# A change to a kernel

A Trainium2 kernel in raw Bass. Each change is traced through the code before it is run; then its result is given, and at the end why.

## The inputs

From the reference program:

~~~python
D_MODEL = 1024
BATCH = 1
SEQ = 512
DEPTH = 4
N_MIXERS = 4
EPS = 1e-6
D_FF = 2816
FFN_CONV = 3
D_RNN = 1280
LRU_BLOCKS = 10
LRU_BLK = D_RNN // LRU_BLOCKS
LRU_CONV = 4
LRU_C = 8.0
D_INNER = 2 * D_MODEL
SSD_HEAD_DIM = 64
SSD_HEADS = D_INNER // SSD_HEAD_DIM
SSD_GROUPS = 4
SSD_HPG = SSD_HEADS // SSD_GROUPS
SSD_STATE = 128
SSD_CONV = 4
SSD_CHUNK = 128
SSD_GN = SSD_GROUPS * SSD_STATE
SSD_CONV_DIM = D_INNER + 2 * SSD_GN
SSD_IN = D_INNER + SSD_CONV_DIM + SSD_HEADS
SWA_HEAD_DIM = 64
SWA_Q_HEADS = D_MODEL // SWA_HEAD_DIM
SWA_KV_HEADS = 4
SWA_GQA = SWA_Q_HEADS // SWA_KV_HEADS
SWA_IN = (SWA_Q_HEADS + 2 * SWA_KV_HEADS) * SWA_HEAD_DIM
WINDOW = 128
SWA_BLOCK = 128
ROPE_THETA = 500000.0
ROT_DIM = SWA_HEAD_DIM // 4
HGRN_EXPAND = 128
HGRN_HEADS = D_MODEL // HGRN_EXPAND
HGRN_DK = HGRN_EXPAND
HGRN_DV = D_MODEL // HGRN_HEADS
HGRN_FD = HGRN_HEADS * HGRN_DK
HGRN_IN = 2 * HGRN_FD + 2 * D_MODEL
HGRN_CHUNK = 64
N_LRU = (DEPTH + 3) // 4
~~~

The reference program's inputs, by name, type and shape:

~~~text
x: float32 [1, 512, 1024]
mix_norm: float32 [4, 1024]
ffn_norm: float32 [4, 1024]
ffn_w_up: float32 [4, 1024, 5632]
ffn_conv_w: float32 [4, 3, 5632]
ffn_conv_b: float32 [4, 5632]
ffn_w_down: float32 [4, 2816, 1024]
lru_w_in: float32 [1, 1024, 2560]
lru_conv_w: float32 [1, 4, 1280]
lru_conv_b: float32 [1, 1280]
lru_w_gate: float32 [1, 10, 128, 256]
lru_b_gate: float32 [1, 10, 256]
lru_lambda: float32 [1, 1280]
lru_w_out: float32 [1, 1280, 1024]
ssd_w_in: float32 [1, 1024, 5152]
ssd_conv_w: float32 [1, 4, 3072]
ssd_conv_b: float32 [1, 3072]
ssd_dt_bias: float32 [1, 32]
ssd_a_log: float32 [1, 32]
ssd_d: float32 [1, 32]
ssd_norm: float32 [1, 2048]
ssd_w_out: float32 [1, 2048, 1024]
swa_w_in: float32 [1, 1024, 1536]
swa_q_norm: float32 [1, 64]
swa_k_norm: float32 [1, 64]
swa_sinks: float32 [1, 16]
swa_w_out: float32 [1, 1024, 1024]
hgrn_w_in: float32 [1, 1024, 4096]
hgrn_norm: float32 [1, 128]
hgrn_w_out: float32 [1, 1024, 1024]
hgrn_lower_bounds: float32 [4, 1024]
~~~

## The kernel

This version passes the check below. Parts that the changes do not touch are left out, as marked.

~~~python
from contextlib import ExitStack
import numpy as np
import concourse.bass as bass
from concourse import mybir
ALU = mybir.AluOpType
ACT = mybir.ActivationFunctionType
AX = mybir.AxisListType
F32 = mybir.dt.float32
BF16 = mybir.dt.bfloat16
F32R = mybir.dt.float32r
I32 = mybir.dt.int32
P = 128
S = 512
D = 1024
DT = D // P
DEPTH = 4
EPS = 1e-6
FF_T = 2816 // P
LRU_T = 1280 // P
LRU_C = 8.0
SSD_T = 2048 // P
SSD_G = 4
SSD_TG = SSD_T // SSD_G
# ... lines 24 to 26 left out
HG_H = 8
RING = 4
PANEL = DT * P
PIECE = 2 * P
# ... lines 31 to 40 stand in the diff
def out_words(job):
    words = {out_panel(job, o, i): (k1 - k0) * P for o in range(DT) for i, (k0, k1) in enumerate(OUT_PARTS[job])}
    return [words[i] for i in range(len(words))]
MIXER_IN = (("lru", 2 * LRU_T), ("ssd", 1 + 10 * SSD_G), ("swa", 12), ("hgrn", 4 * HG_H))
# ... lines 45 to 50 left out
PARAMS = {}
def _columns():
    at = 0
# ... lines 54 to 66 left out
def _constants():
    at = 0
# ... lines 69 to 75 left out
class Core:
    def __init__(self, nc, ctx, dram):
# ... lines 78 to 83 left out
        self.w1 = sb("w_big", [P, RING, PANEL], F32R)
        self.w2 = sb("w_rest", [P, RING, PANEL], BF16)
        self.x1 = sb("x_big", [P, DT, S], F32R)
        self.x2 = sb("x_rest", [P, DT, S], BF16)
        self.rstd = sb("rstd", [P, S])
        self.factor = sb("inner_factor", [P, S])
        self.sq = sb("x_sq", [P, 2, S])
        self.sqsum = sb("x_sqsum", [P, S])
        self.par = sb("params", [P, NPARAM])
        self.shifted_gain = sb("shifted_gain", [P, 2 * DEPTH * DT])
        self.con = sb("consts", [P, NCONST])
        base = self._at
        self.y1 = sb("y_big", [P, SSD_T, S], F32R)
        self.y2 = sb("y_rest", [P, SSD_T, S], BF16)
        self.arena_at = self._at
# ... lines 99 to 106 stand in the diff
        self.ffn_raw = sb("ffn_raw", [P, 2, 2, S + 2])
        self.ffn_silu = sb("ffn_silu_out", [P, 2, S])
        self.ps = ctx.enter_context(nc.psum_tensor("psum", [P, 8, S], F32))
        self._sems = {}
        self.rounded, self.pads = 0, 0
        self.panel0, self.tile0, self.bank0, self.count, p, t, bank = {}, {}, {}, {}, 0, 0, 0
        for name, sizes in ORDER:
            tiles = DT if name in OUT_PARTS else len(sizes)
            if name == "swa_out":
                bank = 2
            self.panel0[name], self.tile0[name], self.bank0[name] = p, t, bank
            self.count[name] = len(sizes)
            p, t, bank = p + len(sizes), t + tiles, (bank + tiles) % 4
    def sb(self, name, shape, dt=F32):
        size = int(np.prod(shape[1:])) * (2 if dt == BF16 else 4)
# ... lines 122 to 129 stand in the diff
        return self._sems[name]
    def p(self, name, i=0):
        a, n = PARAMS[name]
        assert i < n if isinstance(i, int) else True
        return self.par[:, bass.ds(i + a, 1)]
# ... lines 135 to 139 left out
    def bank(self, job, i):
        return (self.bank0[job] + i) % 4
    def free(self, job, i):
        return self.tile0[job] + i + 1
    def evicted(self, job, i):
        return 4 + self.tile0[job] + i + 1
    def split(self, job, i):
        return self.panel0[job] + i + 1
    def used(self, job, i):
        return self.panel0[job] + i + 1
def weights_sync(sp, k, n):
# ... lines 151 to 156 stand in the diff
        n = k.rounded
        slot, lo, words = n % RING, PANEL // 2 if n == 0 else 0, PANELS[n][2]
        if n >= RING:
            act.wait_ge(k.s("panel_used"), n - RING + 1)
        act.wait_ge(k.s(f"panel_landed{slot}"), 16 * (n // RING + 1))
        act.activation(k.w1[:, slot, lo:words], k.w[:, slot, lo:words], ACT.Copy, scale=(SHIFT - 1) / SHIFT
                       ).then_inc(k.s("panel_big"), 1)
        k.rounded += 1
def round_ahead(act, k, job, i):
    round_until(act, k, k.panel0[job] + i + RING)
def weights_gpsimd(pool, k, n):
    slot, lo, words = n % RING, PANEL // 2 if n == 0 else 0, PANELS[n][2]
    pool.wait_ge(k.s("panel_big"), n + 2)
    for at in range(lo, words, PIECE):
# ... lines 171 to 188 stand in the diff
                   ).then_inc(k.s("panel_big"), 1)
def first_rest(dve, k):
    half = PANEL // 2
# ... lines 192 to 200 stand in the diff
    for q in range(k0, k1):
        if fresh is not None:
            pe.wait_ge(k.s("x_hi"), DT * fresh + q + 1)
        pe.matmul(out, k.w1[:, slot, q * m:(q + 1) * m], k.x1[:, q, :], start=q == 0, stop=False)
def in_rest(pe, k, job, i, k0=0, k1=DT, m=P, fresh=None, bank=None):
    slot = k.slot(job, i)
    out = k.ps[0:m, k.bank(job, i) if bank is None else bank, :]
    for q in range(k0, k1):
        if fresh is not None:
            pe.wait_ge(k.s("x_split"), DT * fresh + q + 1)
        mm = pe.matmul(out, k.w2[:, slot, q * m:(q + 1) * m], k.x2[:, q, :], start=False, stop=q == DT - 1)
    if k1 == DT:
        mm.then_inc(k.s("panel_used"), 1)
def in_tile(pe, k, job, i, k0=0, k1=DT, m=P, fresh=None, bank=None):
    in_big(pe, k, job, i, k0, k1, m, fresh, bank)
    pe.wait_ge(k.s("panel_split"), k.split(job, i))
    in_rest(pe, k, job, i, k0, k1, m, fresh, bank)
def in_begin(pe, k, job, i):
    pe.wait_ge(k.s("panel_big"), k.split(job, i) + 1)
    pe.wait_ge(k.s("banks_free"), k.free(job, i))
def out_steps(pe, k, job, o, k0, k1, y1, y2):
    out, kt = k.ps[:, k.bank(job, o), :], OUT_PARTS[job][-1][1]
    for part, (p0, p1) in enumerate(OUT_PARTS[job]):
# ... lines 224 to 241 left out
def gain(k, c, o, n=1):
    a = PARAMS["ffn_norm" if c % 2 else "mix_norm"][0] + DT * (c // 2) + o
    return k.par[:, a:a + n]
# ... lines 245 to 249 left out
def residual_scalar(act, k, c, job):
    for o in range(DT):
        at = DT * c + o
        if job is not None:
            last = out_panel(job, o, len(OUT_PARTS[job]) - 1)
            round_ahead(act, k, job, last - 1)
            act.wait_ge(k.s("banks_free"), k.evicted(job, o))
# ... lines 257 to 262 stand in the diff
            act.wait_ge(k.s("x_split"), DT * c + o - 1)
        act.activation(k.ps[:, 5 + o % 2, :], k.x[:, o, :], ACT.Identity, scale=gain(k, c, o)
                       ).then_inc(k.s("x_scaled"), 1)
        if o >= 3:
            act.wait_ge(k.s("sq_summed"), (DT - 1) * c + o - 2)
        act.activation(k.sq[:, o % 2, :] if o else k.ps[:, 7, :], k.x[:, o, :], ACT.Square
                       ).then_inc(k.s("x_squared"), 1)
# ... lines 270 to 284 stand in the diff
        return
    dve.wait_ge(k.s("x_squared"), DT * c + o + 1)
    if o > 1:
        dve.wait_ge(k.s("sq_summed"), (DT - 1) * c + o - 1)
    dve.tensor_tensor(k.ps[:, 7, :] if o < DT - 1 else k.sqsum[:, :], k.sq[:, o % 2, :], k.ps[:, 7, :], ALU.add
                      ).then_inc(k.s("sq_summed"), 1)
def split_x(dve, k, c, o):
    dve.wait_ge(k.s("x_hi"), DT * c + o + 1)
# ... lines 293 to 309 stand in the diff
        add_to_residual(dve, k, job, o)
        if c is not None:
            split_x(dve, k, c, o)
            sum_squares(dve, k, c, o)
def add_to_residual(dve, k, job, o):
    dve.wait_ge(k.s("panel_used"), k.used(job, out_panel(job, o, len(OUT_PARTS[job]) - 1)))
    x = k.x[:, o, :]
    dve.scalar_tensor_tensor(x, k.ps[:, k.bank(job, o), :], SHIFT, x, ALU.mult, ALU.add
                             ).then_inc(k.s("banks_free"), 1)
def inverse_root(act, k, out, mean, name, n, shift=1.0):
    act.activation(out, mean, ACT.Ln, bias=k.p("eps" if shift == 1.0 else "eps_shifted"), scale=shift ** -2
                   ).then_inc(k.s(name + "_log"), 1)
    act.wait_ge(k.s(name + "_log"), n)
    act.activation(out, out, ACT.Exp, scale=-0.5).then_inc(k.s(name), 1)
# ... lines 324 to 334 left out
def norm_tensor(pe, k, c):
    if c == 0:
        pe.wait_ge(k.s("consts_landed"), 16)
    pe.wait_ge(k.s("sq_summed"), (DT - 1) * (c + 1))
    pe.matmul(k.ps[:, 4, :], k.c("mean"), k.sqsum[:, :], start=True, stop=True
              ).then_inc(k.s("norm_summed"), 1)
class Chain:
    def __init__(self, eng, k, name):
        self.eng, self.k, self.name, self.n = eng, k, name, 0
    def __call__(self, ins):
        self.n += 1
        ins.then_inc(self.k.s(self.name), 1)
        self.eng.wait_ge(self.k.s(self.name), self.n)
class Arena:
    def __init__(self, k, at=0):
        self.k, self.at = k, at
    def take(self, *shape, dt=F32):
        n = int(np.prod(shape))
        words = n if dt != BF16 else (n + 1) // 2
        v = self.k.arena[:, self.at:self.at + words]
        self.at += words
        assert self.at <= self.k.arena.shape[1], self.at
        if dt != F32:
            v = v.bitcast(dt)
        if len(shape) == 1:
            return v
        names = "abcd"[:len(shape)]
        return v.rearrange("p (%s) -> p %s" % (" ".join(names), " ".join(names)),
                           **{n: s for n, s in zip(names, shape)})
# ... lines 364 to 368 left out
    job = f"up{l}"
    for i in range(2 * FF_T):
        in_begin(pe, k, job, i)
        in_tile(pe, k, job, i, fresh=None if i else 2 * l + 1)
        if i == 0:
            norm_tensor(pe, k, 2 * l + 1)
    job, early = f"dn{l}", OUT_EARLY[f"dn{l}"]
# ... lines 376 to 381 left out
def ffn_scalar(act, k, l):
    n, job = FF_T * l, f"up{l}"
    def biased(j, half, out, signal):
        act.wait_ge(k.s("banks_free"), k.evicted(job, up_panel(j, half)))
        act.activation(out, k.ffn_raw[:, j % 2, half, 2:], ACT.Identity,
                       bias=k.p("ffn_conv_b", j + (l * 2 * FF_T + half * FF_T)),
                       scale=k.p("ffn_conv_w", j + ((l * 3 + 2) * 2 * FF_T + half * FF_T))
                       ).then_inc(k.s(signal), 1)
    def high(j):
        act.wait_ge(k.s("ffn_gated"), n + j + 1)
        act.activation(k.g1[:, j, :], k.ps[:, lin_bank(j), :], ACT.Copy, scale=1 / SHIFT
                       ).then_inc(k.s("ffn_hi"), 1)
# ... lines 394 to 410 left out
def ffn_vector(dve, k, l):
# ... lines 412 to 415 left out
        job, i = f"up{l}", up_panel(j, half)
# ... lines 417 to 421 left out
        for tap in (1, 0):
# ... lines 423 to 427 left out
    def gate(j):
        out = k.ps[:, lin_bank(j), :]
        taps(j, 0, out, "ffn_lin_biased", "ffn_lin_tapped")
        dve.wait_ge(k.s("ffn_lin_tapped"), 2 * (n + j + 1))
        dve.wait_ge(k.s("ffn_silu"), n + j + 1)
        dve.tensor_tensor(out, out, k.ffn_silu[:, j % 2, :], ALU.mult).then_inc(k.s("ffn_gated"), 1)
    def rest(j):
        dve.wait_ge(k.s("ffn_hi"), n + j + 1)
        dve.scalar_tensor_tensor(k.g2[:, j, :], k.g1[:, j, :].bitcast(F32), 1 - SHIFT, k.ps[:, lin_bank(j), :],
                                 ALU.mult, ALU.add).then_inc(k.s("g_split"), 1)
    for j in range(FF_T):
# ... lines 439 to 443 left out
        if j:
            rest(j - 1)
    gate(FF_T - 1)
    rest(FF_T - 1)
# ... lines 448 to 457 stand in the diff
    chained(dve.tensor_tensor(z, e, z, ALU.mult))
    chained(dve.tensor_tensor(e, z, z, ALU.mult))
    chained(dve.tensor_scalar(size, e, 1.0 / 17, None, ALU.mult))
    for odd in (15, 13, 11, 9, 7, 5, 3):
        chained(dve.scalar_tensor_tensor(size, size, 1.0 / odd, e, ALU.add, ALU.mult))
    chained(dve.scalar_tensor_tensor(size, size, 1.0, z, ALU.add, ALU.mult))
    chained(dve.scalar_tensor_tensor(out, size, 2.0, out, ALU.mult, ALU.add))
# ... lines 465 to 653 stand in the diff
    def __init__(self, k):
        a = Arena(k)
        self.x = k.y.rearrange("p (g t) s -> p g t s", t=SSD_TG)
# ... lines 657 to 660 left out
        self.raw = a.take(2, S + 3)
# ... lines 662 to 675 left out
        self.dtx, self.size, self.e, self.q = (k.y[:, SSD_TG + n, :] for n in range(4))
# ... lines 677 to 682 left out
SSD_EARLY_ORDER = [(o, q) for o in range(SSD_EARLY) for q in range(SSD_T // 2)]
SSD_EARLY_ORDER += [(o, q) for o in range(SSD_EARLY) for q in range(SSD_T // 2, SSD_EARLY_K)]
def ssd_events():
    ev = [("dt", 0, 0)]
    last = None
    for g in range(SSD_G):
        for i in range(10):
# ... lines 690 to 701 left out
            last = (g, i)
# ... lines 703 to 722 left out
def ssd_tensor(pe, k):
    b = SsdBuffers(k)
    job = "ssd_in"
# ... lines 726 to 728 left out
        in_tile(pe, k, job, 0, m=SSD_ROWS, fresh=2)
# ... lines 730 to 740 left out
            out_steps(pe, k, "ssd_out", o, q, q + 1, k.y1, k.y2)
# ... lines 742 to 758 left out
        pe.wait_ge(k.s("banks_free"), k.evicted(job, ssd_tile(g, 5)))
# ... lines 760 to 786 left out
    def seg(g, r):
# ... lines 788 to 794 left out
        bank = 5 + r % 2
# ... lines 796 to 850 left out
def ssd_scalar(act, k):
# ... lines 852 to 866 left out
    def conv(g, i):
        act.wait_ge(k.s("ssd_raw"), 10 * g + i + 1)
        if i < 6:
            ch = ssd_channel(g, i)
            act.activation(ssd_conv(k, g, i), b.raw[:, i % 2, 3:], ACT.Identity, bias=k.p("ssd_conv_b", ch),
                           scale=k.p("ssd_conv_w", 3 * 24 + ch)).then_inc(k.s("ssd_biased"), 1)
# ... lines 873 to 894 left out
    def out(g, r):
        if r % 2:
# ... lines 897 to 900 left out
            act.activation(k.sq[:, t % 2, :], b.x[:, g, r // 2, :], ACT.Square,
                           scale=mean_scale(SSD_TG * P)).then_inc(k.s("ssd_sq"), 1)
# ... lines 903 to 910 left out
    def early(g, n):
        used = [at for at, (o, q) in enumerate(SSD_EARLY_ORDER) if q in (7, 15) and at < 3 * n]
# ... lines 913 to 919 left out
def ssd_vector(dve, k):
    b = SsdBuffers(k)
    job = "ssd_in"
    R = slice(0, SSD_ROWS)
    pad(dve, k, b.raw[:, :, 0:3])
    norm_vector(dve, k, 2)
    def dt(g, i):
# ... lines 927 to 930 left out
        dve.wait_ge(k.s("panel_used"), k.used(job, 0))
        dve.tensor_tensor(b.dtx[R], k.ps[R, k.bank(job, 0), :], k.rstd[R], ALU.mult
                          ).then_inc(k.s("banks_free"), 1)
        dve.wait_ge(k.s("banks_free"), k.evicted(job, 0))
# ... lines 935 to 941 stand in the diff
        chain(dve.tensor_tensor_scan(b.dtx[R], b.start[R], b.size[R], 0.0, ALU.mult, ALU.add))
        hi, mid = b.e[R].bitcast(BF16)[:, 0:S], b.e[R].bitcast(BF16)[:, S:2 * S]
        chain(dve.tensor_copy(hi, b.dtx[R]))
# ... lines 945 to 949 left out
        dve.tensor_scalar(b.ncs3[R], b.cs3[R], -1.0, None, ALU.mult).then_inc(k.s("ssd_cs"), 1)
# ... lines 951 to 960 left out
    def conv(g, i):
        dve.wait_ge(k.s("panel_used"), k.used(job, ssd_tile(g, i)))
        conv, ci = ssd_conv(k, g, i), 6 * g + i
# ... lines 964 to 971 left out
        for n, tap in enumerate((2, 1, 0)):
# ... lines 973 to 989 left out
    def states(g, part):
        def decay(c):
            dve.wait_ge(k.s("ssd_prev"), 5 * g + 2 * c - 1)
            dve.tensor_tensor(by_head(b.prev[:, c, :]), by_head(b.prev[:, c - 1, :]), heads_of(b.dec, c, g),
                              ALU.mult).then_inc(k.s("ssd_prev"), 1)
# ... lines 995 to 1039 left out
        dve.wait_ge(k.s("banks_free"), k.evicted(job, ssd_tile(g, 9)))
# ... lines 1041 to 1050 left out
    def finish(g, _):
# ... lines 1052 to 1061 left out
        def rest(t):
            n = SSD_TG * g + t
            dve.wait_ge(k.s("ssd_y_hi"), n + 1)
            dve.scalar_tensor_tensor(k.y2[:, n, :], k.y1[:, n, :].bitcast(F32), 1 - SHIFT, k.ps[:, finish_bank(t), :],
                                     ALU.mult, ALU.add).then_inc(k.s("ssd_y_split"), 1)
# ... lines 1067 to 1076 left out
HG_HALVES = 8
# ... lines 1078 to 1094 left out
HG_EARLY = [(HG_H * HG_HALVES + n, n // 3, n % 3 * 2, n % 3 * 2 + 2) for n in range(9)]
HG_EARLY += [(HG_H * HG_HALVES + 10, 3, a, a + 2) for a in (0, 2, 4)]
HG_EARLY += [(HG_H * HG_HALVES + 10, o, 6, HG_EARLY_K) for o in range(4)]
def hgrn_events():
    ev = []
    for slot in range((HG_H - 1) * HG_HALVES + HG_TAIL_AT + HG_TAIL):
        h, half = divmod(slot, HG_HALVES)
# ... lines 1102 to 1115 left out
    job = "hgrn_in"
    chunk = [slice(c * P, (c + 1) * P) for c in range(NC)]
    def half(h, i):
        n, part = 4 * h + i // 2, i % 2
# ... lines 1120 to 1125 left out
        _, o, k0, k1 = HG_EARLY[i]
        pe.wait_ge(k.s("hgrn_y_split"), k1)
        out_steps(pe, k, "hgrn_out", o, k0, k1, k.y1, k.y2)
# ... lines 1129 to 1186 left out
    job = "hgrn_in"
# ... lines 1188 to 1225 left out
    job = "hgrn_in"
# ... lines 1227 to 1245 left out
        which = i // 2
        n = 4 * h + which
        bank = k.bank(job, n)
# ... lines 1249 to 1256 left out
        dve.tensor_tensor(place, k.ps[:, bank, :], k.rstd[:, :], ALU.mult).then_inc(k.s("banks_free"), 1)
# ... lines 1258 to 1333 left out
        t, at = self.table, 0
# ... lines 1335 to 1337 left out
        self.raw = a.take(2, S)
# ... lines 1339 to 1344 left out
        self.mx, self.neg, self.sum, self.esink, self.inv = (a.take(2, 2, 2) for _ in range(5))
SWA_SCORE_AT = 12
SWA_EARLY = [(24, 0, 0, 2), (25, 0, 2, 4), (25, 1, 0, 2), (26, 1, 2, 4), (27, 0, 4, 5), (27, 1, 4, 5),
# ... lines 1348 to 1376 left out
    job = "swa_in"
# ... lines 1378 to 1380 left out
            pe.wait_ge(k.s("banks_free"), 4 + k.tile0[job] + max(i - 1, 0))
        half = DT // 2
# ... lines 1383 to 1386 left out
        _, o, k0, k1 = SWA_EARLY[i]
# ... lines 1388 to 1390 left out
        out_steps(pe, k, "swa_out", o, k0, k1, k.y1, k.y2)
# ... lines 1392 to 1462 left out
def swa_scalar(act, k):
    b = SwaBuffers(k)
    job = "swa_in"
# ... lines 1466 to 1493 left out
    def scale(t, m):
# ... lines 1495 to 1513 left out
def swa_vector(dve, k):
    b = SwaBuffers(k)
    job = "swa_in"
# ... lines 1517 to 1546 left out
    def score(t, m):
# ... lines 1548 to 1558 left out
        at = sink0 + 8 * (t // 4) + t % 4
# ... lines 1560 to 1565 left out
    def scale(t, m):
# ... lines 1567 to 1590 left out
def program(nc, dram, layers):
    with ExitStack() as ctx:
# ... lines 1593 to 1595 left out
        def _(sp):
            n, half = PARAMS["ffn_norm"][0], PANEL // 2
# ... lines 1598 to 1607 left out
            for j in (2, 3):
                sp.dma_start(k.w[:, j, 0:PANEL], dram["lru_in"][j]).then_inc(k.s(f"panel_landed{j}"), 16)
            sp.dma_start(LruBuffers(k).gate_w, dram["lru_gates"]).then_inc(k.s("lru_gate_landed"), 16)
            for n in range(RING, len(PANELS)):
                weights_sync(sp, k, n)
            for o in range(DT):
                sp.wait_ge(k.s("banks_free"), k.evicted(f"dn{layers[-1]}", o))
                sp.dma_start(dram["out"][:, o, :], k.x[:, o, :]).then_inc(k.s("out_stored"), 16)
            sp.wait_ge(k.s("out_stored"), 16 * DT)
        @block.gpsimd
# ... lines 1618 to 1625 stand in the diff
                MIX_TENSOR[l](pe, k)
                out_tensor(pe, k, f"{MIXER[l]}_out", f"{MIXER[l]}_y_split", OUT_BEGUN[l])
                ffn_tensor(pe, k, l)
        @block.scalar
        def _(act):
# ... lines 1631 to 1634 left out
            for l in layers:
                MIX_SCALAR[l](act, k)
                act.wait_ge(k.s("gains_shifted"), 2 * DEPTH)
# ... lines 1638 to 1642 left out
                    norm_scalar(act, k, 2 * l + 2)
        @block.vector
        def _(dve):
            dve.memset(k.rstd[:, :], 0.0).then_inc(k.s("banks_free"), 4)
# ... lines 1647 to 1655 stand in the diff
                ffn_vector(dve, k, l)
                residual_vector(dve, k, 2 * l + 2 if l != layers[-1] else None, f"dn{l}")
MIXER = ("lru", "ssd", "swa", "hgrn")
def panels(w, kt, groups):
    w = w.reshape(kt, P, -1)
    return np.stack([np.ascontiguousarray(w[:, :, g].transpose(1, 0, 2)).reshape(P, -1) for g in groups])
# ... lines 1662 to 1664 left out
    for part, (k0, k1) in enumerate(OUT_PARTS[job]):
# ... lines 1666 to 1669 left out
def span(*starts, width=P):
    return np.concatenate([np.arange(a, a + width) for a in starts])
def columns(v):
    return np.ascontiguousarray(np.asarray(v).reshape(-1, P).T)
def ssd_panels(w):
    x, B, C, dt = SSD_T * P, 2 * SSD_T * P, (2 * SSD_T + SSD_G) * P, (2 * SSD_T + 2 * SSD_G) * P
    first = panels(w, DT, [span(dt, dt, dt, width=SSD_DT)])
    first = np.pad(first, ((0, 0), (0, 0), (0, DT * P - first.shape[2])))
    groups = []
    for g in range(SSD_G):
        at = SSD_TG * P * g
# ... lines 1681 to 1686 left out
def swa_table():
# ... lines 1688 to 1704 left out
    half = (i[:, None] // 64 == i // 64) / 64
# ... lines 1706 to 1709 left out
    return np.stack(m, axis=1).astype(np.int32)
def layout(inputs):
    a = {n: np.asarray(v) for n, v in inputs.items()}
    out = {"x": a["x"][0].T.reshape(DT, P, S).transpose(1, 0, 2)}
# ... lines 1714 to 1720 stand in the diff
        "eps": np.full((P, 1), EPS, np.float32),
        "eps_shifted": np.full((P, 1), EPS / SHIFT ** 2, np.float32),
        "mix_norm": columns(a["mix_norm"]), "ffn_norm": columns(a["ffn_norm"]),
# ... lines 1724 to 1772 left out
~~~

## The check

Each version is built for the chip and then run in the instruction-level simulator with its race detector on. The run must end, and the outputs must be finite and agree with the reference within bounds. A version can fail by a data race, a semaphore race, a deadlock, NaN or inf, wrong values, a read of memory that it has not written, or a refusal by the build. The simulator fills memory that was never written with NaN and refuses most reads of bytes that still belong to an earlier tile.

## Change 1, to the kernel above

~~~diff
--- before.py
+++ after.py
@@ -31,10 +31,10 @@
 SHIFT = 512.0
 def parts(bounds):
     return list(zip(bounds, bounds[1:]))
-OUT_PARTS = {"lru_out": parts((0, 5, 10)), "ssd_out": parts((0, 8, 16)), "swa_out": parts((0, 8)),
+OUT_PARTS = {"lru_out": parts((0, 8, 10)), "ssd_out": parts((0, 8, 16)), "swa_out": parts((0, 8)),
              "hgrn_out": parts((0, 8))}
 OUT_PARTS.update({f"dn{l}": parts((0, 8, 15, 22)) for l in range(DEPTH)})
-OUT_EARLY = {"lru_out": 2, "ssd_out": 4, "swa_out": 2, "hgrn_out": 4, **{f"dn{l}": 2 for l in range(DEPTH)}}
+OUT_EARLY = {"lru_out": 4, "ssd_out": 4, "swa_out": 2, "hgrn_out": 4, **{f"dn{l}": 2 for l in range(DEPTH)}}
 def out_panel(job, o, part):
     early, n = OUT_EARLY[job], len(OUT_PARTS[job])
     return part * early + o if o < early else n * o + part
@@ -99,8 +99,6 @@
         self.arena = sb("arena", [P, (SBUF_END - self._at) // 4])
         self._at = base
         self.y = sb("y_plain", [P, SSD_T, S])
-        self.lru_gate_big = self.over_arena("lru_gate_big", LRU_PAIRS_AT, [P, LRU_T * 256], F32R)
-        self.lru_conv_big = self.over_arena("lru_conv_big", LRU_PAIRS_AT + LRU_T * 256, [P, 2, S], F32R)
         self._at = base
         self.g1 = sb("g_big", [P, FF_T, S], F32R)
         self.g2 = sb("g_rest", [P, FF_T, S], BF16)
@@ -122,8 +120,6 @@
         at = self._at
         self._at = (at + size + 31) // 32 * 32
         return self.nc.alloc_sbuf_tensor_at(name, shape, dt, offset=at)
-    def over_arena(self, name, word, shape, dt):
-        return self.nc.alloc_sbuf_tensor_at(name, shape, dt, offset=self.arena_at + 4 * word)
     def s(self, name):
         if name not in self._sems:
             self._sems[name] = self._ctx.enter_context(self.nc.semaphore(name))
@@ -151,6 +147,8 @@
     job, i, words = PANELS[n]
     if n >= RING:
         sp.wait_ge(k.s("panel_split"), n - RING + 1)
+    if n == RING:
+        sp.wait_ge(k.s("first_rest"), 1)
     sp.dma_start(k.w[:, n % RING, 0:words], k.dram[job][i][:, 0:words]).then_inc(k.s(f"panel_landed{n % RING}"), 16)
 def round_until(act, k, last):
     while k.rounded <= min(last, len(PANELS) - 1):
@@ -171,18 +169,6 @@
         a = slice(at, min(at + PIECE, words))
         rest = pool.tensor_tensor(k.w2[:, slot, a], k.w[:, slot, a], k.w1[:, slot, a].bitcast(F32), ALU.subtract)
     rest.then_inc(k.s("panel_split"), 1)
-def gate_weights_scalar(act, k, part):
-    b = LruBuffers(k)
-    a = b.gate_parts[part]
-    act.wait_ge(k.s("lru_gate_landed"), 16)
-    act.activation(b.gate_big[:, a], b.gate_w[:, a], ACT.Copy, scale=(SHIFT - 1) / SHIFT
-                   ).then_inc(k.s("lru_gate_big"), 1)
-def gate_weights_gpsimd(pool, k, part):
-    b = LruBuffers(k)
-    a = b.gate_parts[part]
-    pool.wait_ge(k.s("lru_gate_big"), part + 1)
-    pool.tensor_tensor(b.gate_rest[:, a], b.gate_w[:, a], b.gate_big[:, a].bitcast(F32), ALU.subtract
-                       ).then_inc(k.s("lru_gate_w"), 1)
 def first_round(act, k):
     act.wait_ge(k.s("first_landed"), 16)
     act.activation(k.w1[:, 0, 0:PANEL // 2], k.w[:, 0, 0:PANEL // 2], ACT.Copy, scale=(SHIFT - 1) / SHIFT
@@ -192,9 +178,6 @@
     dve.wait_ge(k.s("panel_big"), 1)
     dve.tensor_tensor(k.w2[:, 0, 0:half], k.w[:, 0, 0:half], k.w1[:, 0, 0:half].bitcast(F32), ALU.subtract
                       ).then_inc(k.s("first_rest"), 1)
-def paired(pe, out, w_big, w_rest, a_big, a_rest, start, stop):
-    pe.matmul(out, w_big, a_big, start=start, stop=False)
-    return pe.matmul(out, w_rest, a_rest, start=False, stop=stop)
 def in_big(pe, k, job, i, k0=0, k1=DT, m=P, fresh=None, bank=None):
     slot = k.slot(job, i)
     out = k.ps[0:m, k.bank(job, i) if bank is None else bank, :]
@@ -257,6 +240,8 @@
             round_ahead(act, k, job, last)
         else:
             act.wait_ge(k.s(f"x{o}_landed"), 16)
+            if o == 2:
+                round_until(act, k, 0)
         act.activation(k.x1[:, o, :], k.x[:, o, :], ACT.Identity, scale=k.shifted_gain[:, at:at + 1]
                        ).then_inc(k.s("x_hi"), 1)
         if o >= 2:
@@ -270,15 +255,8 @@
 def first_scalar(act, k):
     act.wait_ge(k.s("gains_landed"), 16)
     first_round(act, k)
-    for o in range(DT):
-        act.wait_ge(k.s("x_scaled"), o + 1)
-        act.activation(k.x1[:, o, :], k.ps[:, 5 + o % 2, :], ACT.Copy, scale=1 / SHIFT).then_inc(k.s("x_hi"), 1)
-        if o >= 3:
-            act.wait_ge(k.s("sq_summed"), o - 2)
-        act.activation(k.sq[:, o % 2, :] if o else k.ps[:, 7, :], k.x[:, o, :], ACT.Square
-                       ).then_inc(k.s("x_squared"), 1)
-        if o == 1:
-            round_until(act, k, 0)
+    act.wait_ge(k.s("gains_shifted"), 1)
+    residual_scalar(act, k, 0, None)
     round_until(act, k, 2)
 def sum_squares(dve, k, c, o):
     if o == 0:
@@ -293,17 +271,16 @@
     dve.wait_ge(k.s("x_scaled"), DT * c + o + 1)
     dve.scalar_tensor_tensor(k.x2[:, o, :], k.x1[:, o, :].bitcast(F32), 1 - SHIFT, k.ps[:, 5 + o % 2, :],
                              ALU.mult, ALU.add).then_inc(k.s("x_split"), 1)
+def shift_gain(dve, k, c):
+    dve.tensor_scalar(k.shifted_gain[:, DT * c:DT * (c + 1)], gain(k, c, 0, DT), 1 / SHIFT, None, ALU.mult
+                      ).then_inc(k.s("gains_shifted"), 1)
 def first_vector(dve, k):
     dve.wait_ge(k.s("gains_landed"), 16)
+    shift_gain(dve, k, 0)
     for o in range(DT):
-        dve.wait_ge(k.s(f"x{o}_landed"), 16)
-        if o >= 2:
-            dve.wait_ge(k.s("x_split"), o - 1)
-        dve.tensor_scalar(k.ps[:, 5 + o % 2, :], k.x[:, o, :], gain(k, 0, o), None, ALU.mult
-                          ).then_inc(k.s("x_scaled"), 1)
+        split_x(dve, k, 0, o)
         if o == 0:
             first_rest(dve, k)
-        split_x(dve, k, 0, o)
         sum_squares(dve, k, 0, o)
 def residual_vector(dve, k, c, job):
     for o in range(DT):
@@ -448,10 +425,10 @@
 def softplus_scalar(act, k, name, n_abs, e):
     act.wait_ge(k.s(name), 2)
     act.activation(e, n_abs, ACT.Exp, scale=-1.0).then_inc(k.s(name + "_exp"), 1)
-def softplus_vector(dve, k, name, x, size, e, z, out):
-    chained = Chain(dve, k, name)
+def softplus_begin(dve, chained, x, size, out):
     chained(dve.tensor_scalar(out, x, 0.0, None, ALU.max))
     chained(dve.scalar_tensor_tensor(size, x, -1.0, x, ALU.mult, ALU.max))
+def softplus_end(dve, k, name, chained, size, e, z, out):
     dve.wait_ge(k.s(name + "_exp"), 1)
     chained(dve.tensor_scalar(z, e, 2.0, None, ALU.add))
     chained(dve.reciprocal(z, z))
@@ -465,189 +442,258 @@
 class LruBuffers:
     def __init__(self, k):
         a = Arena(k)
-        self.gate = a.take(2, S)
-        self.inner = a.take(2, S)
+        self.gate = a.take(4, S)
         self.raw = a.take(2, S + 3)
-        self.tanh_r, self.tanh_i, self.a, self.th, self.s, self.wu, self.h = (a.take(S) for _ in range(7))
+        self.conv, self.a, self.th, self.root = (a.take(2, S) for _ in range(4))
         self.half_rate = a.take(LRU_T)
         self.neg_half_rate = a.take(LRU_T)
         self.half_bias = a.take(2 * LRU_T)
         self.nlam, self.t0, self.t1, self.t2, self.t3 = (a.take(LRU_T) for _ in range(5))
         self.gate_w = a.take(LRU_T * 256)
-        self.gate_rest = a.take(LRU_T * 256, dt=BF16)
-        self.conv_rest = a.take(2, S, dt=BF16)
-        self.gate_big, self.conv_big = k.lru_gate_big, k.lru_conv_big
-        assert a.at <= LRU_PAIRS_AT
-        self.gate_parts = (slice(0, 512), slice(512, LRU_T * 256))
-LRU_PAIRS_AT = 11136
 GELU_A = float(np.sqrt(2.0 / np.pi))
 GELU_B = GELU_A * 0.044715
-LRU_BEGUN = 7
-def conv_bank(u):
-    return 7 if u else 4
+LRU_BEGUN = 8
+def raw_tile(j):
+    return 4 * (j // 2) + j % 2
+def gate_tile(j):
+    return raw_tile(j) + 2
+def r_bank(k, j):
+    return k.ps[:, 4 if j % 2 else 5, :]
+def i_bank(k, j):
+    return k.ps[:, 7 if j % 2 else 6, :]
 def lru_tensor(pe, k):
     b = LruBuffers(k)
-    job, T = "lru_in", LRU_T
-    def project(j):
-        for i in (2 * j, 2 * j + 1):
-            if i:
-                in_begin(pe, k, job, i)
-                in_tile(pe, k, job, i)
-                continue
-            pe.wait_ge(k.s("panel_big"), 1)
-            pe.wait_ge(k.s("banks_free"), k.free(job, 0))
-            in_big(pe, k, job, 0, 0, DT // 2, fresh=0)
-            pe.wait_ge(k.s("panel_big"), k.split(job, 0) + 1)
-            in_big(pe, k, job, 0, DT // 2, DT, fresh=0)
-            pe.wait_ge(k.s("first_rest"), 1)
-            in_rest(pe, k, job, 0, 0, DT // 2, fresh=0)
-            pe.wait_ge(k.s("panel_split"), k.split(job, 0))
-            in_rest(pe, k, job, 0, DT // 2, DT, fresh=0)
-            norm_tensor(pe, k, 0)
+    job = "lru_in"
+    def first():
+        pe.wait_ge(k.s("panel_big"), 1)
+        pe.wait_ge(k.s("banks_free"), k.free(job, 0))
+        in_big(pe, k, job, 0, 0, DT // 2, fresh=0)
+        pe.wait_ge(k.s("panel_big"), k.split(job, 0) + 1)
+        in_big(pe, k, job, 0, DT // 2, DT, fresh=0)
+        pe.wait_ge(k.s("first_rest"), 1)
+        in_rest(pe, k, job, 0, 0, DT // 2, fresh=0)
+        pe.wait_ge(k.s("panel_split"), k.split(job, 0))
+        in_rest(pe, k, job, 0, DT // 2, DT, fresh=0)
+        norm_tensor(pe, k, 0)
+    def project(i):
+        in_begin(pe, k, job, i)
+        in_tile(pe, k, job, i)
     def gates(j):
-        pe.wait_ge(k.s("lru_conv_split"), j + 1)
+        pe.wait_ge(k.s("banks_free"), k.evicted(job, raw_tile(j)))
+        if j == 0:
+            pe.wait_ge(k.s("lru_gate_landed"), 16)
+        if j >= 2:
+            pe.wait_ge(k.s("lru_y_split"), j - 1)
+        at = j * 2 * P
+        pe.matmul(r_bank(k, j), b.gate_w[:, at:at + P], b.conv[:, j % 2, :], start=True, stop=True
+                  ).then_inc(k.s("lru_r_done"), 1)
+        pe.matmul(i_bank(k, j), b.gate_w[:, at + P:at + 2 * P], b.conv[:, j % 2, :], start=True, stop=True
+                  ).then_inc(k.s("lru_i_done"), 1)
+    for j in range(0, LRU_T, 2):
         if j:
-            pe.wait_ge(k.s("lru_gates_read"), j * 2)
-            pe.wait_ge(k.s("lru_s"), j)
-        if j in (0, 2):
-            pe.wait_ge(k.s("lru_gate_w"), 1 + j // 2)
-        for half in range(2):
-            a = slice(j * 256 + half * P, j * 256 + (half + 1) * P)
-            paired(pe, k.ps[:, 5 + half, :], b.gate_big[:, a], b.gate_rest[:, a],
-                   b.conv_big[:, j % 2, :], b.conv_rest[:, j % 2, :], True, True
-                   ).then_inc(k.s("lru_i_done" if half else "lru_r_done"), 1)
-    project(0)
-    project(1)
-    gates(0)
-    for j in range(2, T):
-        project(j)
-        gates(j - 1)
+            project(raw_tile(j))
+        else:
+            first()
+        project(raw_tile(j + 1))
+        project(gate_tile(j))
+        gates(j)
+        project(gate_tile(j + 1))
+        gates(j + 1)
     pe.wait_ge(k.s("lru_y_split"), LRU_BEGUN)
-    out_steps(pe, k, "lru_out", 0, 0, LRU_BEGUN, k.y1, k.y2)
-    gates(T - 1)
-    out_steps(pe, k, "lru_out", 1, 0, LRU_BEGUN, k.y1, k.y2)
+    for o in range(OUT_EARLY["lru_out"]):
+        out_steps(pe, k, "lru_out", o, 0, LRU_BEGUN, k.y1, k.y2)
 def lru_scalar(act, k):
     b = LruBuffers(k)
     job = "lru_in"
+    def bias(j):
+        act.wait_ge(k.s("lru_raw"), j + 1)
+        act.activation(k.ps[:, k.bank(job, raw_tile(j)), :], b.raw[:, j % 2, 3:], ACT.Identity,
+                       bias=k.p("lru_conv_b", j), scale=k.p("lru_conv_w", j + 3 * LRU_T)
+                       ).then_inc(k.s("lru_biased"), 1)
+        round_ahead(act, k, job, raw_tile(j))
+    def square(j):
+        act.wait_ge(k.s("lru_gate"), j + 1)
+        act.activation(k.ps[:, k.bank(job, gate_tile(j)), :], b.gate[:, j % 4, :], ACT.Square,
+                       scale=float(np.sqrt(GELU_B))).then_inc(k.s("lru_gate_sq"), 1)
+    def gelu(j):
+        act.wait_ge(k.s("lru_inner"), j + 1)
+        inner = k.ps[:, k.bank(job, gate_tile(j)), :]
+        act.activation(inner, inner, ACT.Tanh).then_inc(k.s("lru_gate_tanh"), 1)
+    def gates(j):
+        r, i, u = r_bank(k, j), i_bank(k, j), j % 2
+        act.wait_ge(k.s("lru_r_done"), j + 1)
+        act.activation(r, r, ACT.Tanh, bias=b.half_bias[:, bass.ds(j, 1)], scale=0.5).then_inc(k.s("lru_gates_read"), 1)
+        act.wait_ge(k.s("lru_i_done"), j + 1)
+        act.activation(i, i, ACT.Tanh, bias=b.half_bias[:, bass.ds(j + LRU_T, 1)], scale=0.5
+                       ).then_inc(k.s("lru_gates_read"), 1)
+    def decay(j):
+        r, u = r_bank(k, j), j % 2
+        rate, neg = b.half_rate[:, bass.ds(j, 1)], b.neg_half_rate[:, bass.ds(j, 1)]
+        act.wait_ge(k.s("lru_gates_read"), 2 * j + 1)
+        if j >= 2:
+            act.wait_ge(k.s("lru_y"), 3 * (j - 2) + 2)
+        act.activation(b.a[:, u, :], r, ACT.Exp, bias=rate, scale=rate).then_inc(k.s("lru_decay"), 1)
+        if j >= 2:
+            act.wait_ge(k.s("lru_s"), j - 1)
+        act.activation(b.th[:, u, :], r, ACT.Tanh, bias=neg, scale=neg).then_inc(k.s("lru_decay"), 1)
+    def square_decay(j):
+        act.wait_ge(k.s("lru_decay"), 3 * j + 2)
+        act.activation(r_bank(k, j), b.a[:, j % 2, :], ACT.Square).then_inc(k.s("lru_decay"), 1)
+    def root(j):
+        act.wait_ge(k.s("lru_s"), j + 2)
+        act.activation(b.root[:, :, :], b.root[:, :, :], ACT.Sqrt, scale=0.25).then_inc(k.s("lru_root"), 1)
+    def high(j):
+        act.wait_ge(k.s("lru_y"), 3 * j + 3)
+        act.activation(k.y1[:, j, :], r_bank(k, j), ACT.Copy, scale=1 / SHIFT).then_inc(k.s("lru_y_hi"), 1)
     softplus_scalar(act, k, "lru_softplus", b.t0, b.t1)
-    def decay(j):
-        act.wait_ge(k.s("lru_r_done"), j + 1)
-        act.activation(b.tanh_r, k.ps[:, 5, :], ACT.Tanh, bias=b.half_bias[:, bass.ds(j, 1)], scale=0.5 * SHIFT
-                       ).then_inc(k.s("lru_gates_read"), 1)
-        act.wait_ge(k.s("lru_i_done"), j + 1)
-        act.activation(b.tanh_i, k.ps[:, 6, :], ACT.Tanh, bias=b.half_bias[:, bass.ds(j + LRU_T, 1)],
-                       scale=0.5 * SHIFT).then_inc(k.s("lru_gates_read"), 1)
-        act.wait_ge(k.s("lru_gates_read"), j * 2 + 1)
-        rate, neg = b.half_rate[:, bass.ds(j, 1)], b.neg_half_rate[:, bass.ds(j, 1)]
-        act.activation(b.a, b.tanh_r, ACT.Exp, bias=rate, scale=rate).then_inc(k.s("lru_decay"), 1)
-        act.activation(b.th, b.tanh_r, ACT.Tanh, bias=neg, scale=neg).then_inc(k.s("lru_decay"), 1)
-        act.wait_ge(k.s("lru_decay"), j * 3 + 1)
-        act.activation(k.ps[:, 5, :], b.a, ACT.Square).then_inc(k.s("lru_decay"), 1)
-    def unit(j, u, conv, rec):
-        if conv:
-            act.wait_ge(k.s("banks_free"), k.evicted(job, 2 * j))
-            act.activation(b.inner[:, u, :], b.gate[:, u, :], ACT.Square).then_inc(k.s("lru_gate_sq"), 1)
-            act.wait_ge(k.s("banks_free"), k.evicted(job, 2 * j + 1))
-            if j >= 2:
-                act.wait_ge(k.s("lru_y_split"), j - 1)
-            act.activation(k.ps[:, conv_bank(u), :], b.raw[:, u, 3:], ACT.Identity, bias=k.p("lru_conv_b", j),
-                           scale=k.p("lru_conv_w", j + 3 * LRU_T)).then_inc(k.s("lru_biased"), 1)
-            if j == 0:
-                gate_weights_scalar(act, k, 0)
-            round_ahead(act, k, job, 2 * j + 1)
-            if j == 0:
-                gate_weights_scalar(act, k, 1)
-        else:
-            round_ahead(act, k, "lru_out", 0)
-        if rec:
-            decay(j - 1)
-        if conv:
-            act.wait_ge(k.s("lru_inner"), j * 2 + 2)
-            act.activation(b.inner[:, u, :], b.inner[:, u, :], ACT.Tanh).then_inc(k.s("lru_gate_tanh"), 1)
-            act.wait_ge(k.s("lru_tapped"), j * 3 + 3)
-            act.activation(b.conv_big[:, u, :], k.ps[:, conv_bank(u), :], ACT.Copy, scale=1 / SHIFT
-                           ).then_inc(k.s("lru_conv_hi"), 1)
-        if rec:
-            r = j - 1
-            act.wait_ge(k.s("lru_s"), r + 1)
-            act.activation(b.s, b.s, ACT.Sqrt).then_inc(k.s("lru_root"), 1)
-            act.wait_ge(k.s("lru_y"), r * 3 + 3)
-            act.activation(k.y1[:, r, :], k.ps[:, conv_bank(1 - u), :], ACT.Copy, scale=1 / SHIFT
-                           ).then_inc(k.s("lru_y_hi"), 1)
+    round_until(act, k, 3)
     act.wait_ge(k.s("lru_constants"), 3)
-    unit(0, 0, True, False)
-    for j in range(1, LRU_T):
-        unit(j, j % 2, True, True)
-    unit(LRU_T, LRU_T % 2, False, True)
+    for j in range(0, LRU_T, 2):
+        if j:
+            root(j - 2)
+        bias(j)
+        if j:
+            high(j - 2)
+        bias(j + 1)
+        if j:
+            high(j - 1)
+        square(j)
+        gates(j)
+        gelu(j)
+        decay(j)
+        round_ahead(act, k, job, gate_tile(j))
+        square_decay(j)
+        square(j + 1)
+        round_ahead(act, k, job, gate_tile(j + 1))
+        gelu(j + 1)
+        gates(j + 1)
+        decay(j + 1)
+        square_decay(j + 1)
+    last = LRU_T - 2
+    root(last)
+    high(last)
+    high(last + 1)
 def lru_vector(dve, k):
     b = LruBuffers(k)
     job = "lru_in"
+    def raw(j):
+        dve.wait_ge(k.s("panel_used"), k.used(job, raw_tile(j)))
+        if j >= 2:
+            dve.wait_ge(k.s("banks_free"), k.evicted(job, raw_tile(j - 2)))
+        dve.tensor_tensor(b.raw[:, j % 2, 3:], k.ps[:, k.bank(job, raw_tile(j)), :], k.rstd[:, :], ALU.mult
+                          ).then_inc(k.s("lru_raw"), 1)
+    def tap(j, n):
+        conv, at = k.ps[:, k.bank(job, raw_tile(j)), :], 2 - n
+        if n == 0:
+            dve.wait_ge(k.s("lru_biased"), j + 1)
+        else:
+            dve.wait_ge(k.s("lru_tapped"), 2 * j + n)
+        if n == 2 and j >= 2:
+            dve.wait_ge(k.s("lru_gated"), j - 1)
+        dve.scalar_tensor_tensor(b.conv[:, j % 2, :] if n == 2 else conv, b.raw[:, j % 2, at:at + S],
+                                 k.p("lru_conv_w", j + at * LRU_T), conv, ALU.mult, ALU.add
+                                 ).then_inc(k.s("banks_free" if n == 2 else "lru_tapped"), 1)
+    def gate(j):
+        dve.wait_ge(k.s("panel_used"), k.used(job, gate_tile(j)))
+        if j >= 4:
+            dve.wait_ge(k.s("lru_y"), 3 * (j - 4) + 3)
+        dve.tensor_tensor(b.gate[:, j % 4, :], k.ps[:, k.bank(job, gate_tile(j)), :], k.rstd[:, :], ALU.mult
+                          ).then_inc(k.s("lru_gate"), 1)
+    def inner(j):
+        dve.wait_ge(k.s("lru_gate_sq"), j + 1)
+        bank = k.ps[:, k.bank(job, gate_tile(j)), :]
+        dve.scalar_tensor_tensor(bank, bank, GELU_A, b.gate[:, j % 4, :], ALU.add, ALU.mult
+                                 ).then_inc(k.s("lru_inner"), 1)
+    def gelu(j):
+        dve.wait_ge(k.s("lru_gate_tanh"), j + 1)
+        dve.scalar_tensor_tensor(b.gate[:, j % 4, :], k.ps[:, k.bank(job, gate_tile(j)), :], 1.0, b.gate[:, j % 4, :],
+                                 ALU.add, ALU.mult).then_inc(k.s("banks_free"), 1)
+    def kept(j):
+        dve.wait_ge(k.s("lru_decay"), 3 * j + 3)
+        if j >= 2:
+            dve.wait_ge(k.s("lru_y"), 3 * (j - 2) + 1)
+        dve.scalar_tensor_tensor(b.root[:, j % 2, :], r_bank(k, j), 1.0, b.th[:, j % 2, :], ALU.add, ALU.mult
+                                 ).then_inc(k.s("lru_s"), 1)
+    def gated(j):
+        dve.wait_ge(k.s("lru_gates_read"), 2 * j + 2)
+        i = i_bank(k, j)
+        dve.scalar_tensor_tensor(i, i, 1.0, b.conv[:, j % 2, :], ALU.add, ALU.mult).then_inc(k.s("lru_gated"), 1)
+    def rooted(j):
+        dve.wait_ge(k.s("lru_root"), j // 2 + 1)
+        dve.wait_ge(k.s("lru_gated"), j + 1)
+        i = i_bank(k, j)
+        dve.tensor_tensor(i, i, b.root[:, j % 2, :], ALU.mult).then_inc(k.s("lru_y"), 1)
+    def scan(j):
+        dve.wait_ge(k.s("lru_y"), 3 * j + 1)
+        dve.tensor_tensor_scan(r_bank(k, j), b.a[:, j % 2, :], i_bank(k, j), 0.0, ALU.mult, ALU.add
+                               ).then_inc(k.s("lru_y"), 1)
+    def joined(j):
+        dve.wait_ge(k.s("lru_y"), 3 * j + 2)
+        dve.wait_ge(k.s("banks_free"), k.evicted(job, gate_tile(j)))
+        y = r_bank(k, j)
+        dve.scalar_tensor_tensor(y, b.gate[:, j % 4, :], 0.5, y, ALU.mult, ALU.mult).then_inc(k.s("lru_y"), 1)
+    def rest(j):
+        dve.wait_ge(k.s("lru_y_hi"), j + 1)
+        dve.scalar_tensor_tensor(k.y2[:, j, :], k.y1[:, j, :].bitcast(F32), 1 - SHIFT, r_bank(k, j), ALU.mult, ALU.add
+                                 ).then_inc(k.s("lru_y_split"), 1)
     dve.tensor_scalar(b.nlam, k.par[:, PARAMS["lru_lambda"][0]:PARAMS["lru_lambda"][0] + LRU_T], -1.0, None,
                       ALU.mult).then_inc(k.s("lru_nlam"), 1)
     dve.wait_ge(k.s("lru_nlam"), 1)
-    softplus_vector(dve, k, "lru_softplus", b.nlam, b.t0, b.t1, b.t2, b.t3)
-    dve.tensor_scalar(b.half_rate, b.t3, -LRU_C / 2, None, ALU.mult).then_inc(k.s("lru_constants"), 1)
-    dve.tensor_scalar(b.neg_half_rate, b.t3, LRU_C / 2, None, ALU.mult).then_inc(k.s("lru_constants"), 1)
+    softplus = Chain(dve, k, "lru_softplus")
+    softplus_begin(dve, softplus, b.nlam, b.t0, b.t3)
     bias0 = PARAMS["lru_b_gate"][0]
     dve.tensor_scalar(b.half_bias, k.par[:, bias0:bias0 + 2 * LRU_T], 0.5, None, ALU.mult
                       ).then_inc(k.s("lru_constants"), 1)
     pad(dve, k, b.raw[:, :, 0:3])
     norm_vector(dve, k, 0)
-    def unit(j, u, here, rec):
-        r, v = j - 1, 1 - u
-        conv, past = k.ps[:, conv_bank(u), :], k.ps[:, conv_bank(v), :]
-        if here:
-            dve.wait_ge(k.s("panel_used"), k.used(job, 2 * j))
-            dve.tensor_tensor(b.gate[:, u, :], k.ps[:, k.bank(job, 2 * j), :], k.rstd[:, :], ALU.mult
-                              ).then_inc(k.s("banks_free"), 1)
-            dve.wait_ge(k.s("panel_used"), k.used(job, 2 * j + 1))
-            dve.tensor_tensor(b.raw[:, u, 3:], k.ps[:, k.bank(job, 2 * j + 1), :], k.rstd[:, :], ALU.mult
-                              ).then_inc(k.s("banks_free"), 1)
-            dve.wait_ge(k.s("lru_gate_sq"), j + 1)
-            dve.tensor_scalar(b.inner[:, u, :], b.inner[:, u, :], GELU_B, GELU_A, ALU.mult, ALU.add
-                              ).then_inc(k.s("lru_inner"), 1)
-            dve.wait_ge(k.s("lru_inner"), j * 2 + 1)
-            dve.tensor_tensor(b.inner[:, u, :], b.inner[:, u, :], b.gate[:, u, :], ALU.mult
-                              ).then_inc(k.s("lru_inner"), 1)
-            dve.wait_ge(k.s("lru_biased"), j + 1)
-            for n, tap in enumerate((2, 1, 0)):
-                if n:
-                    dve.wait_ge(k.s("lru_tapped"), j * 3 + n)
-                dve.scalar_tensor_tensor(conv, b.raw[:, u, tap:tap + S],
-                                         k.p("lru_conv_w", j + tap * LRU_T), conv, ALU.mult, ALU.add).then_inc(k.s("lru_tapped"), 1)
-        if rec:
-            dve.wait_ge(k.s("lru_decay"), r * 3 + 3)
-            dve.scalar_tensor_tensor(b.s, k.ps[:, 5, :], 1.0, b.th, ALU.add, ALU.mult).then_inc(k.s("lru_s"), 1)
-            dve.wait_ge(k.s("lru_gates_read"), r * 2 + 2)
-            dve.scalar_tensor_tensor(b.wu, b.tanh_i, 1.0, past, ALU.add, ALU.mult).then_inc(k.s("lru_gated"), 1)
-        if here:
-            dve.wait_ge(k.s("lru_tapped"), j * 3 + 3)
-            dve.wait_ge(k.s("lru_conv_hi"), j + 1)
-            dve.scalar_tensor_tensor(b.conv_rest[:, u, :], b.conv_big[:, u, :].bitcast(F32), 1 - SHIFT, conv,
-                                     ALU.mult, ALU.add).then_inc(k.s("lru_conv_split"), 1)
-        if rec:
-            dve.wait_ge(k.s("lru_gated"), r + 1)
-            dve.wait_ge(k.s("lru_root"), r + 1)
-            dve.scalar_tensor_tensor(b.wu, b.wu, 0.5, b.s, ALU.mult, ALU.mult).then_inc(k.s("lru_y"), 1)
-            dve.wait_ge(k.s("lru_y"), r * 3 + 1)
-            dve.tensor_tensor_scan(b.h, b.a, b.wu, 0.0, ALU.mult, ALU.add).then_inc(k.s("lru_y"), 1)
-        if here:
-            dve.wait_ge(k.s("lru_gate_tanh"), j + 1)
-            dve.scalar_tensor_tensor(b.gate[:, u, :], b.inner[:, u, :], 1.0, b.gate[:, u, :],
-                                     ALU.add, ALU.mult).then_inc(k.s("lru_gelu"), 1)
-        if rec:
-            dve.wait_ge(k.s("lru_y"), r * 3 + 2)
-            dve.wait_ge(k.s("lru_gelu"), r + 1)
-            dve.scalar_tensor_tensor(past, b.gate[:, v, :], 0.5, b.h, ALU.mult, ALU.mult
-                                     ).then_inc(k.s("lru_y"), 1)
-            dve.wait_ge(k.s("lru_y"), r * 3 + 3)
-            dve.wait_ge(k.s("lru_y_hi"), r + 1)
-            dve.scalar_tensor_tensor(k.y2[:, r, :], k.y1[:, r, :].bitcast(F32), 1 - SHIFT, past, ALU.mult, ALU.add
-                                     ).then_inc(k.s("lru_y_split"), 1)
-    unit(0, 0, True, False)
-    for j in range(1, LRU_T):
-        unit(j, j % 2, True, True)
-    unit(LRU_T, LRU_T % 2, False, True)
+    for j in range(0, LRU_T + 2, 2):
+        old, new = j >= 2, j < LRU_T
+        if old:
+            kept(j - 1)
+            gated(j - 1)
+        if new:
+            raw(j)
+        if j == 0:
+            softplus_end(dve, k, "lru_softplus", softplus, b.t0, b.t1, b.t2, b.t3)
+            dve.tensor_scalar(b.half_rate, b.t3, -LRU_C / 2, None, ALU.mult).then_inc(k.s("lru_constants"), 1)
+            dve.tensor_scalar(b.neg_half_rate, b.t3, LRU_C / 2, None, ALU.mult).then_inc(k.s("lru_constants"), 1)
+        if old:
+            rooted(j - 2)
+        if new:
+            tap(j, 0)
+        if old:
+            scan(j - 2)
+        if new:
+            tap(j, 1)
+        if old:
+            joined(j - 2)
+            rooted(j - 1)
+        if new:
+            tap(j, 2)
+        if old:
+            scan(j - 1)
+        if new:
+            raw(j + 1)
+        if old:
+            rest(j - 2)
+        if new:
+            tap(j + 1, 0)
+        if old:
+            joined(j - 1)
+        if new:
+            tap(j + 1, 1)
+            tap(j + 1, 2)
+        if old:
+            rest(j - 1)
+        if new:
+            gate(j)
+            inner(j)
+            gelu(j)
+            kept(j)
+            gated(j)
+            gate(j + 1)
+            inner(j + 1)
+            gelu(j + 1)
 SSD_DT = 32
 SSD_ROWS = 3 * SSD_DT
 class SsdBuffers:
@@ -935,7 +981,9 @@
         dve.tensor_scalar(b.dtx[R], b.dtx[R], k.p("ssd_dt_bias")[R], None, ALU.add
                           ).then_inc(k.s("ssd_dt_raw"), 1)
         dve.wait_ge(k.s("ssd_dt_raw"), 1)
-        softplus_vector(dve, k, "ssd_softplus", b.dtx[R], b.size[R], b.e[R], b.q[R], b.dt[R])
+        softplus = Chain(dve, k, "ssd_softplus")
+        softplus_begin(dve, softplus, b.dtx[R], b.size[R], b.dt[R])
+        softplus_end(dve, k, "ssd_softplus", softplus, b.size[R], b.e[R], b.q[R], b.dt[R])
         dve.wait_ge(k.s("ssd_ea"), 1)
         chain = Chain(dve, k, "ssd_chain")
         chain(dve.tensor_scalar(b.size[R], b.dt[R], b.ea, -1.0, ALU.mult, ALU.mult))
@@ -1618,8 +1666,6 @@
         def _(pool):
             for n in range(len(PANELS)):
                 weights_gpsimd(pool, k, n)
-                if n in (3, 5):
-                    gate_weights_gpsimd(pool, k, n // 5)
         @block.tensor
         def _(pe):
             for l in layers:
@@ -1647,9 +1693,8 @@
             first_vector(dve, k)
             dve.wait_ge(k.s("consts_landed"), 16)
             dve.wait_ge(k.s("params_landed"), 16)
-            for c in range(2 * DEPTH):
-                dve.tensor_scalar(k.shifted_gain[:, DT * c:DT * (c + 1)], gain(k, c, 0, DT), 1 / SHIFT, None, ALU.mult
-                                  ).then_inc(k.s("gains_shifted"), 1)
+            for c in range(1, 2 * DEPTH):
+                shift_gain(dve, k, c)
             for l in layers:
                 MIX_VECTOR[l](dve, k)
                 residual_vector(dve, k, 2 * l + 1, f"{MIXER[l]}_out")
@@ -1714,7 +1759,8 @@
     for l in range(DEPTH):
         out[f"up{l}"] = panels(a["ffn_w_up"][l], DT, [span(t * P) for j in range(FF_T) for t in (FF_T + j, j)])
         out[f"dn{l}"] = out_panels(f"dn{l}", a["ffn_w_down"][l])
-    out["lru_in"] = panels(a["lru_w_in"][0], DT, [span(t * P) for j in range(LRU_T) for t in (j, LRU_T + j)])
+    out["lru_in"] = panels(a["lru_w_in"][0], DT, [span(t * P) for j in range(0, LRU_T, 2)
+                                                    for t in (LRU_T + j, LRU_T + j + 1, j, j + 1)])
     out["lru_gates"] = a["lru_w_gate"][0].transpose(1, 0, 2).reshape(P, -1)
     out["lru_out"] = out_panels("lru_out", a["lru_w_out"][0])
     par = {
~~~

### Trace

1. The hunks in order.
 - `OUT_PARTS`/`OUT_EARLY`: lru_out parts become 8+2 and early outputs 4.
 - `over_arena` and the F32R gate/conv tensors are removed.
 - `weights_sync` gains a `first_rest` wait at n=4.
 - The gate-weight splitting helpers, `paired` and their semaphores are removed.
 - The start now goes through `residual_scalar`, `shift_gain` and `split_x`, on banks 5, 6 and 7.
 - Softplus is split in begin/end.
 - The LRU is rewritten: tile order raw, raw, gate, gate; banks 4/5 for r and 6/7 for i; plain fp32 gate matmuls.
 - SSD calls the split softplus; Pool drops the gate pieces; `gains_shifted` starts its later loop at 1.
 - `lru_in` panels are permuted.

2. Start. Does ACT read `shifted_gain` before it exists? DVE runs `shift_gain(dve, k, 0)` after `gains_landed`; ACT waits `gains_shifted` 1. Later c=1..7 add 7, total 8 = `2 * DEPTH`, the later wait. For o=0 ACT writes x1, then bank 5, then bank 7; DVE `split_x` waits `x_hi` 1 and `x_scaled` 1. At o=2 ACT waits `x_split` 1 before bank 5 again. At o=3 it waits `sq_summed` 1 before reusing `sq[1]`. At o=7 these waits are 6 and 5. Panel 0's second half is rounded at o=2, whose own wait is on its DMA only.

3. Staging slot 0. Panel 4 overwrites `k.w[:,0]`, whose first half DVE reads in `first_rest`. Sync waits `panel_split` 1 for Pool's half and `first_rest` 1 for DVE's. ACT's reads precede `panel_big` 2, which Pool waited for. All three readers are covered.

4. Softplus. DVE begin makes counts 1 and 2; ACT waits 2, reads t0, writes t1. End waits the exp, continues the same `Chain` at 3, and uses t0..t3 in the old roles. ACT then does `round_until(act, k, 3)` and waits `lru_constants` 3. Could that block raw(0), which DVE does before end? raw(0) needs `panel_used` 1, from PE's `first()`, which needs panel 0 only. No cycle. The bodies of `norm_vector` and the ACT prologue are left out.

5. Tile order and `banks_free`. `raw_tile` gives 0,1,4,5,...,16,17; `gate_tile` 2,3,6,7,...,18,19. The layout stacks LRU_T+j, LRU_T+j+1, j, j+1; formerly the second of each pair (LRU_T+j) fed raw, so halves agree. DVE increments at tap(j,2), tap(j+1,2), gelu(j), gelu(j+1): tiles 4p..4p+3 in order. With 4 initial counts, `evicted(job, 2)` = 7 is met exactly by gelu(0).

6. First trip, j=0. PE: tiles 0, 1, 2, gates(0), 3, gates(1). DVE: raw(0), taps of 0, raw(1), taps of 1, gate(0), inner(0), gelu(0), kept(0), gated(0), gate(1), inner(1), gelu(1). ACT: bias(0), bias(1), square(0), gates(0), gelu(0), decay(0), square_decay(0), square(1), gelu(1), gates(1), decay(1), square_decay(1).
 gates(0) on PE needs count 5, tap(0,2), already before gate(0) on DVE. DVE gelu(0) needs ACT tanh, behind ACT gates(0), fed by PE. ACT square(1) needs gate(1), which follows kept(0) waiting `lru_decay` 3, given by square_decay(0) earlier. All advance.

7. Middle trip, j=2. DVE kept(1) waits decay 6; ACT root(0) waits `lru_s` 2; rooted(0) waits `lru_root` 1. Then tap(2,0) needs bias(2), after root(0) on ACT. rest(0) needs high(0), which waits `lru_y` 3 from joined(0), earlier on DVE. tap(3,0) needs bias(3), behind high(0). rest(1) needs high(1), which waits `lru_y` 6, joined(1). PE gates(2) waits `lru_y_split` 1, and has already projected tiles 4, 5, 6 that DVE wants. No cycle shows. `lru_y` order is rooted, scan, joined for 0, then for 1, so 3j+1..3j+3 hold.

8. Buffers two deep. `conv[0]` at tap(2,2) waits `lru_gated` 1; gated(0) waited `lru_gates_read` 2, so both PE matmuls had read it. `b.a[0]` at decay(2) waits `lru_y` 2, scan(0). `th[0]` waits `lru_s` 1, kept(0). `root[0]` at kept(2) waits `lru_y` 1, rooted(0), which itself followed the in-place Sqrt over both halves. `raw[0]` at raw(2) waits `evicted(raw_tile(0))`. `gate` is four deep and waits joined(j-4). Every reuse has its wait, including those within DVE.

9. PSUM. r bank 5: PE writes, ACT Tanh in place, Exp and Tanh read after `lru_gates_read`, Square overwrites after `lru_decay` 3j+2, DVE kept after 3j+3, scan, joined, ACT high, DVE rest; gates(j+2) waits that rest. i bank: gated, rooted, scan, then the same rest guards reuse. Is bank 5 or 6 still held by the start at gates(0)? tap(0,2) follows all `split_x` on DVE. Bank 4's norm sum: gates(1) needs tap(1,2), needing ACT bias(1), after the normalisation raw(0) already used through `rstd`. In the residual afterwards, ACT writes bank 5 only after `evicted(job, 0)`, behind rest(9) on DVE.

10. Operands. The PSUM page lets a VectorE instruction take one tensor input from PSUM; scan, gated, kept, joined and rest each take one. Outputs to PSUM are fp32. The gate matmuls are fp32 by fp32, 512 columns, one bank, start and stop true.

11. Values. Gate sums are no longer divided by 512, and the Tanh scale drops from `0.5 * SHIFT` to 0.5. GELU: Square with sqrt(B) gives B·g², plus A, times g, as before. Sqrt with 0.25 replaces the 0.5 factor in wu. Agreed.

12. Panels at the end. ACT's last `round_ahead(..., gate_tile(9))` reaches panel 23, waiting `panel_used` 20; square(9) already implies tile 19 used. So early out panels 20..23 are rounded. PE waits `lru_y_split` 8, given in trip j=8 by rest(7). Early tile 3 needs banks_free 24, gelu(9), which needs only ACT. Residual o=0: last=4, rounding to 27 needs used 24, the four early panels; then panel 24 (o=0, part 1, 256 words) completes. o=4: last=9, rounding to panel 32 needs used 29, PE's o=4 part 0. This moves. `out_steps`, `out_tensor` and `OUT_BEGUN` are left out; 8 falls on a part boundary, and their handling cannot be read here.

13. Arena: gate 2048, raw 1030, four pairs 4096, small 90, gate_w 2560, total 9824 words, below the old 11136 mark. gate_w is written by the DMA and PE waits `lru_gate_landed` 16. Other users of `paired` are not visible.

14. Weighing: no fault found. The riskiest new access is the reuse of the r and i banks by PE, closed by `pe.wait_ge(k.s("lru_y_split"), j - 1)`. The remaining doubt is the unseen out-projection code at the new boundary. The forecast is that it passes.

Verdict before the run: it passes the check (chance of passing: 83 in 100).

### Result

The version passed the check.

## Why change 1 passed

A near version failed with a data race:

~~~text
RaceCondition: Single-core race (core 0)
WRITE(w_panel_50) without proper synchronization with prior op READ(w_panel_50) which is DVE instruction #4, but this WRITE is only synchronized with DVE instructions through #2. The current op is SDMA packets on HWDGE queue of SP (qSPDynamicHW) engines 0,1,2,3,4,5,6,7,8,9,10,11,12,13,14,15 (#17 on engine 0).
Prior Instruction I-16661 : DVE TensorTensor wait:S[panel_big]>=1 out=[dt.bfloat16@w_rest_52_set:[[4096, 128], [1, 512]]] in=[dt.float32@w_panel_50_set:[[4096, 128], [1, 512]], dt.float32@w_big_51_set:[[4096, 128], [1, 512]]] op=AluOpType.subtract  update:S[first_rest]++1
[cut]
~~~

From that version to this one:

~~~diff
--- before.py
+++ after.py
@@ -148,4 +148,6 @@
     if n >= RING:
         sp.wait_ge(k.s("panel_split"), n - RING + 1)
+    if n == RING:
+        sp.wait_ge(k.s("first_rest"), 1)
     sp.dma_start(k.w[:, n % RING, 0:words], k.dram[job][i][:, 0:words]).then_inc(k.s(f"panel_landed{n % RING}"), 16)
 def round_until(act, k, last):
@@ -557,10 +559,10 @@
             high(j - 1)
         square(j)
-        round_ahead(act, k, job, gate_tile(j))
         gates(j)
         gelu(j)
         decay(j)
+        round_ahead(act, k, job, gate_tile(j))
+        square_decay(j)
         square(j + 1)
-        square_decay(j)
         round_ahead(act, k, job, gate_tile(j + 1))
         gelu(j + 1)
~~~

The place most exposed is staging slot 0 of `k.w`. DVE's `first_rest` reads its first half while panel 4 is due to be loaded over it. The added `sp.wait_ge(k.s("first_rest"), 1)` at `n == RING` keeps the DMA behind that read.

The near version lacks those lines. Its message names exactly this pair: the DMA's write of `w_panel_50` against I-16661, the DVE subtract that updates `first_rest`. That is DVE instruction #4 (memset, `shift_gain`, `split_x`, `first_rest`), while the write was ordered only through #2, the `shift_gain` that ACT waits for by `gains_shifted`. `panel_split` 1 covers Pool's read, not DVE's.

The kernel before the change had no such wait either. There ACT rounded panel 0's second half after `x_scaled` 2, a DVE write placed behind `first_rest`, so `panel_split` 1 implied it. Now `round_until(act, k, 0)` at `o == 2` precedes any wait on `split_x`. The rule is the message's, read with the code.

The near diff also moves `square_decay(j)` ahead of `square(j + 1)`. In the old order `kept(0)` would wait for `square_decay(0)`, behind `square(1)`, which waits for `gate(1)`, after `kept(0)`: likely a deadlock, not run that far.

On a chip. No chip run of this version is shown, and a pass in the simulator leaves that open.

The trace in hindsight. Step 3 decided it: it names the three readers of slot 0 and quotes `first_rest` 1. Step 6 closes the second difference, `square_decay(0)` ahead of `square(1)`.

Two side remarks are false. Step 4, "which needs panel 0 only": `first()` passes `fresh=0`, so it also waits `x_hi` and `x_split` up to 8. Step 12, "which needs only ACT": gelu(9) follows gate(9) on DVE, which waits `panel_used` for tile 19 from PE. Neither creates a cycle.

The doubt in step 12 about the left-out `out_steps`, `out_tensor` and `OUT_BEGUN` is settled for the simulator by the pass, as are the left-out bodies in step 4.

To carry over. When a change removes or moves a wait at the start of a kernel, list every engine that reads a staging slot and check that the refill still follows each one, since an old wait may have covered a reader only by way of another engine.
